# A change to a kernel

A Trainium2 kernel in raw Bass. Each change is traced through the code before it is run; then its result is given, and at the end why.

## The inputs

From the reference program:

~~~python
D_MODEL = 2048
BATCH = 1
SEQ = 256
DEPTH = 1
HEAD_DIM = 128
MIX_WIDTH = D_MODEL
N_HEADS = MIX_WIDTH // HEAD_DIM
N_HEADS_MOBA = N_HEADS // 2
N_HEADS_DIL = N_HEADS - N_HEADS_MOBA
W_MOBA = N_HEADS_MOBA * HEAD_DIM
W_DIL = N_HEADS_DIL * HEAD_DIM
QKV_SPLITS = (W_MOBA, 2 * W_MOBA, 3 * W_MOBA, 3 * W_MOBA + W_DIL, 3 * W_MOBA + 2 * W_DIL)
ROT_DIM = HEAD_DIM // 4
ROPE_THETA = 500000.0
MOBA_BLOCK = 256
MOBA_TOPK = 3
MOBA_QCHUNK = 32
DIL_PAIRS = ((128, 1), (512, 4), (2048, 16))
DIL_BLOCK = 128
D_FF = 4 * D_MODEL
CONV_WIDTH = 3
RMS_EPS = 1e-6
SCALE = HEAD_DIM ** -0.5
NEG = -1e30
kernel_name = 'hymba_moba_dilated_convffn_block'
_drawn_inputs = setup_inputs
def setup_inputs(seed: int = 0) -> dict:
    key = jax.random.key(seed)
    ks = jax.random.split(key, 14)
    f32 = jnp.float32
    def nrm(k, shape, scale):
        return jax.random.normal(k, shape, f32) * scale
    def gain(k, n):
        return 1.0 + 0.02 * jax.random.normal(k, (DEPTH, n), f32)
    return {
        'x': jax.random.normal(ks[0], (BATCH, SEQ, D_MODEL), f32),
        'positions': jnp.broadcast_to(jnp.arange(SEQ, dtype=jnp.int32), (BATCH, SEQ)),
        'attn_pre_g': gain(ks[1], D_MODEL),
        'w_qkv': nrm(ks[2], (DEPTH, D_MODEL, 3 * MIX_WIDTH), D_MODEL ** -0.5),
        'moba_out_g': gain(ks[3], W_MOBA),
        'dil_out_g': gain(ks[4], W_DIL),
        'w_o': nrm(ks[5], (DEPTH, MIX_WIDTH, D_MODEL), MIX_WIDTH ** -0.5),
        'attn_post_g': gain(ks[6], D_MODEL),
        'ffn_pre_g': gain(ks[7], D_MODEL),
        'w_gate': nrm(ks[8], (DEPTH, D_MODEL, D_FF), D_MODEL ** -0.5),
        'w_up': nrm(ks[9], (DEPTH, D_MODEL, D_FF), D_MODEL ** -0.5),
        'conv_w': nrm(ks[10], (DEPTH, CONV_WIDTH, D_FF), CONV_WIDTH ** -0.5),
        'conv_b': nrm(ks[11], (DEPTH, D_FF), 0.01),
        'w_down': nrm(ks[12], (DEPTH, D_FF, D_MODEL), D_FF ** -0.5),
        'ffn_post_g': gain(ks[13], D_MODEL),
    }
def setup_inputs(seed=0):
    import zlib
    import numpy as np
    out = dict(_drawn_inputs(seed))
    spreads = {}
    factors = {'moba_out_g': 17.632,
     'dil_out_g': 16.813,
     'attn_post_g': 3.406,
     'ffn_pre_g': 3.417,
     'conv_b': 24.02,
     'ffn_post_g': 16.659}
    for name, (base, spread) in spreads.items():
        noise = np.random.default_rng([zlib.crc32(name.encode()), seed]).standard_normal(out[name].shape)
        drawn = base * np.exp(spread * noise) if base else spread * noise
        out[name] = __import__('jax').numpy.asarray(drawn.astype(out[name].dtype))
    for name, factor in factors.items():
        out[name] = (out[name] * factor).astype(out[name].dtype)
    return out
~~~

## The kernel

This version passes the check below. Parts that the changes do not touch are left out, as marked.

~~~python
from contextlib import ExitStack
import concourse.bass as bass
from concourse import mybir
ALU = mybir.AluOpType
ACT = mybir.ActivationFunctionType
AX_X = mybir.AxisListType.X
F32 = mybir.dt.float32
F32R = mybir.dt.float32r
I32 = mybir.dt.int32
P = 128
SEQ = 256
D = 2048
# ... lines 13 to 17 left out
TT = SEQ // P
KT = D // P
FT = DFF // P
CHUNK = 512
# ... lines 22 to 25 left out
RING = 4
CHUNK_UNITS = KT // 2
QUAD_UNITS = 3 * CHUNK_UNITS
OUT_CHUNKS = D // CHUNK
O_START = QUADS * QUAD_UNITS
O_UNITS = OUT_CHUNKS * CHUNK_UNITS
F_START = O_START + O_UNITS
F_ITERS = DFF // CHUNK
F_UNITS = 2 * CHUNK_UNITS
D_START = F_START + F_ITERS * F_UNITS
# ... lines 36 to 39 left out
EPS = 1e-6
# ... lines 41 to 48 left out
class Chain:
    def __init__(self, eng, sem):
        self.eng, self.sem, self.base, self.n = eng, sem, 0, 0
    def link(self, ins):
        ins.then_inc(self.sem, 1)
        self.n += 1
    def settle(self):
        self.eng.wait_ge(self.sem, self.base + self.n)
# ... lines 57 to 65 left out
def layer_kernel(nc, x, positions, attn_pre_g, w_qkv, moba_dil_g, w_o, attn_post_g, ffn_pre_g,
                 w_gate, w_up, conv, w_down, ffn_post_g, identity, score_mask, key_count,
                 rope_cols, out):
    with ExitStack() as ctx:
# ... lines 70 to 77 left out
        resid = sb("resid", [P, TT, D])
        hT = sb("hT", [P, KT, 2, SEQ], F32R)
        hT_hi, hT_lo = hT[:, :, 0, :], hT[:, :, 1, :]
# ... lines 81 to 83 left out
        ident = sb("ident", [P, P])
        ones = sb("ones", [P, P])
        diag = sb("diag", [P, TT, P])
        post_g = sb("post_g", [P, D])
        ffn_g = sb("ffn_g", [P, D])
# ... lines 89 to 97 left out
        sumsq = sb("sumsq", [P, TT])
        var = sb("var", [P, TT])
        rms_row = sb("rms_row", [P, TT])
        y_sumsq = sb("y_sumsq", [P, TT, OUT_CHUNKS])
        x_sumsq = sb("x_sumsq", [P, TT, OUT_CHUNKS])
        group_row = sb("group_row", [P, TT])
        chunk_trash = sb("chunk_trash", [P, CHUNK])
# ... lines 105 to 110 stand in the diff
        arena = sb("arena", [P, ARENA // 4])
        arena_at = nc.sbuf_base - ARENA
        plan = {"at": 0}
        def place(name, shape, dt=F32, at=None):
            if at is not None:
                plan["at"] = at
            size = 4
            for n in shape[1:]:
                size *= n
            t = nc.alloc_sbuf_tensor_at(name, shape, dt, offset=arena_at + plan["at"])
            plan["at"] += size
            assert plan["at"] <= ARENA, (name, plan["at"])
            return t
        mixT_hi = place("mixT_hi", [P, KT, SEQ], F32R, at=0)
        mixT_lo = place("mixT_lo", [P, KT, SEQ], F32R)
        oT = place("oT", [P, HEADS, SEQ])
        qT = place("qT", [P, CT, SEQ])
        kT = place("kT", [P, CT, SEQ])
        V = place("V", [P, TT, CHUNK])
        masked = place("masked", [P, KEYS])
# ... lines 131 to 137 stand in the diff
        count_t = place("count_t", [P, 2, KEYS])
        row_max = sb("row_max", [P, TT])
        neg_max = sb("neg_max", [P, TT])
        den = sb("den", [P, TT])
        rden = sb("rden", [P, TT])
        y_gain = place("y_gain", [P, TT, D], at=48 * KIB)
        aT = place("aT", [P, FT, SEQ], at=0)
# ... lines 145 to 149 left out
        trash = place("trash", [P, TT, D], at=0)
        y_out = place("y_out", [P, TT, D], at=0)
        square_out = place("square_out", [P, TT * OUT_CHUNKS, CHUNK])
        angle = place("angle", [ROT, SEQ], at=48 * KIB)
# ... lines 154 to 156 left out
        X_PARTS = ((0, 256), (256, 512), (512, 1024), (1024, 1536), (1536, 2048))
        OPENING, WARM_UP = 3, 8
        table_warm = sb("table_warm", [P, 1])
        psum = ctx.enter_context(nc.psum_tensor("psum", [P, 8 * CHUNK], F32))
        bank = [psum[:, b * CHUNK:(b + 1) * CHUNK] for b in range(8)]
        Q_BANK, V_BANK, WARM_BANK, S_BANK, O_BANK = 0, 2, 5, 6, 7
# ... lines 163 to 165 left out
        PAIR_BANKS = ((0, 1), (2, 3), (4, 5), (0, 1))
        FIRST_K_BANKS = ((4, 5), (6, 7))
        HEAD_ORDER = tuple((part, 2 * pair + h) for pair in range(2) for part in range(2) for h in range(2))
        HEAD_PLACE = {head: place for place, head in enumerate(HEAD_ORDER)}
        FIRST_HEAD_AT = (12, 13, 16, 17, 18, 19, 20, 21)
# ... lines 171 to 176 stand in the diff
            return bank[UP_BANKS[kk if b == 0 else (b + 1) % 4]]
        s_x = [sem(f"x_loaded{q}") for q in range(len(X_PARTS))]
        s_open_w = [sem(f"opening_weights_left_half{n}") for n in range(OPENING)]
        s_open_hi = sem("opening_w_hi_left_half_ready")
        s_open_lo = sem("opening_w_lo_left_half_ready")
# ... lines 182 to 193 left out
        s_front_xT = sem("front_k_tiles_transposed")
        s_front_hi = sem("front_hT_hi_ready")
        s_front_lo = sem("front_hT_lo_ready")
        s_hT_hi = sem("hT_hi_ready")
        s_hT_lo = sem("hT_lo_ready")
        s_resid = sem("resid_updated")
        s_sumsq = sem("sumsq_ready")
        s_var = sem("var_ready")
# ... lines 202 to 225 left out
        s_sq_sum = sem("squares_added")
# ... lines 227 to 230 left out
        s_y_sq = sem("y_squared")
# ... lines 232 to 251 left out
        o_units = ([(c, kp) for c in range(OUT_CHUNKS) for kp in range(HALF)]
                   + [(c, kp) for c in range(OUT_CHUNKS) for kp in range(HALF, CHUNK_UNITS)])
        o_last = {c: max(m for m, (cc, _) in enumerate(o_units) if cc == c) for c in range(OUT_CHUNKS)}
# ... lines 255 to 257 left out
        LAST_CHUNK_AT = (OUT_CHUNKS - 1) * HALF
        GROUP_B_AT = OUT_CHUNKS * HALF
# ... lines 260 to 273 left out
        def y_done(c):
            return O_START + o_last[c] + 1
        def gate_done(i):
            return i * F_UNITS + (F_START + CHUNK_UNITS)
        def up_done(i):
# ... lines 279 to 285 stand in the diff
        qkv_rows = w_qkv.rearrange("(k p) n -> p k n", p=P)
        o_rows = w_o.rearrange("(k p) n -> p k n", p=P)
        gate_rows = w_gate.rearrange("(k p) n -> p k n", p=P)
        up_rows = w_up.rearrange("(k p) n -> p k n", p=P)
        down_rows = w_down.rearrange("(k p) n -> p k n", p=P)
        block = ctx.enter_context(nc.Block())
        @block.sync
        def _(sp):
# ... lines 294 to 297 left out
            def load_x(q):
                cs = slice(*X_PARTS[q])
                sp.dma_start(resid[:, :, cs], x_rows[:, :, cs]).then_inc(s_x[q], 16)
# ... lines 301 to 303 left out
            def load_quad(i):
                def at(part):
# ... lines 306 to 308 left out
                for n in range(QUAD_UNITS):
# ... lines 310 to 319 left out
                    elif n < 2 * CHUNK_UNITS:
                        part, pair = PAIR_PHASES[n // PAIR_UNITS] if not first else (1, n // PAIR_UNITS - 2)
                        kq = n % PAIR_UNITS
                        load(rnd, s, qkv_rows[:, 4 * kq:4 * kq + 4, bass.ds(at(part) + pair * PAIR, PAIR)], 4)
                    else:
                        kp = n % CHUNK_UNITS
                        load(rnd, s, qkv_rows[:, 2 * kp:2 * kp + 2, bass.ds(at(2), CHUNK)], 2)
# ... lines 327 to 332 left out
            sp.dma_start(ident[:, :], identity).then_inc(s_ident, 16)
# ... lines 334 to 338 left out
            sp.dma_start(post_g[:, :], attn_post_g.to_broadcast((P, D))).then_inc(s_post_g, 16)
# ... lines 340 to 343 left out
            def load_ffn(i):
                for n in range(F_UNITS):
                    rows = gate_rows if n < CHUNK_UNITS else up_rows
                    kp = n % CHUNK_UNITS
                    load(i * (F_UNITS // RING) + F_START // RING + n // RING, n % RING,
                         rows[:, 2 * kp:2 * kp + 2, bass.ds(i * CHUNK, CHUNK)], 2)
            load_ffn(0)
            sp.dma_start(ffn_g[:, :], ffn_post_g.to_broadcast((P, D))).then_inc(s_ffn_g, 16)
# ... lines 352 to 358 left out
            for t in range(TT):
                for c in (0, 2):
                    sp.wait_ge(s_res, t * OUT_CHUNKS + c + 1)
                    sp.dma_start(out_rows[:, t, c * CHUNK:(c + 1) * CHUNK],
                                 y_out[:, t, c * CHUNK:(c + 1) * CHUNK]).then_inc(s_store, 16)
            sp.wait_ge(s_store, 16 * OUT_CHUNKS * TT)
        @block.scalar
        def _(act):
# ... lines 367 to 381 left out
            def opening_row_high(k):
                act.wait_ge(s_open_xT, k + 1)
                kk = k % 2
                nc.scalar.activation(hT_hi[:, k, :], opening_bank(k // 2, kk)[:, kk * SEQ:(kk + 1) * SEQ],
                                     ACT.Copy, scale=cols[:, k:k + 1]).then_inc(s_hT_hi, 1)
            def residual_high(b, done, gain):
                act.wait_ge(s_xT, done + b + 1)
                for kk in range(2):
                    k = 2 * b + kk
# ... lines 391 to 400 stand in the diff
                    act.wait_ge(s_resid, resid_done(c, t))
                cs = slice(c * CHUNK, (c + 1) * CHUNK)
                nc.scalar.activation(trash[:, t, cs], resid[:, t, cs], ACT.Square,
                                     accum_out=x_sumsq[:, t, c:c + 1]).then_inc(s_sumsq, 1)
# ... lines 405 to 411 stand in the diff
                                                 bias=neg_max[:, t:t + 1]).then_inc(s_exp, 1)
                    if n == at[h] + 7:
                        act.wait_ge(s_pT, g + 1)
                        nc.scalar.copy(pT[:, :], bank[O_BANK][:, 0:KEYS]).then_inc(s_pT_out, 1)
                    if n == at[h] + 8:
# ... lines 417 to 424 stand in the diff
                c = cross_count(i, place)
                if not (isinstance(i, int) and i == 0 and c < 2):
                    act.wait_ge(s_qk_sum, c - 1)
                nc.scalar.copy(gate_cross[place % 2][:, :],
                               bank[head_bank(i, place)][:, SEQ:2 * SEQ]).then_inc(s_qk_cross, 1)
            def v_rows(i):
                act.wait_ge(s_used, v_done(i))
                for t in range(TT):
                    nc.scalar.activation(V[:, t, :], bank[V_BANK + t][:, :], ACT.Copy,
# ... lines 434 to 486 left out
            def y_squares(c, t, b, signal):
                wait_from(act, signal, c * TT + t)
                nc.scalar.activation(chunk_trash[:, :], bank[b][:, :], ACT.Square,
                                     accum_out=y_sumsq[:, t, c:c + 1]).then_inc(signal, 1)
            for m in range(O_UNITS):
# ... lines 492 to 497 left out
                for c in range(OUT_CHUNKS - 1):
                    if m == min(o_last[c] + 4, O_UNITS - 1):
                        act.wait_ge(s_used, y_done(c))
                        for t in range(TT):
                            y_squares(c, t, 2 * c + t, s_y_sq)
            def high_parts_ahead(n0, n1):
                for n in range(n0, n1):
                    high_part((F_START + n) // RING, n % RING)
            c = OUT_CHUNKS - 1
            act.wait_ge(s_y_first, 1)
            y_squares(c, 0, 2 * c, s_y_sq)
            high_parts_ahead(0, 2)
            for k in range(FRONT):
                front_row_high(0, k)
            act.wait_ge(s_used, y_done(c))
            y_squares(c, 1, 2 * c + 1, s_y_sq)
            high_parts_ahead(2, RING - 1)
            for k in range(FRONT):
                front_row_high(1, k)
            resid_waits[0] = True
            def gate_cross_out(i, n):
# ... lines 519 to 524 left out
                nc.scalar.copy(gate_cross[j % 2][:, :],
                               bank[GATE_BANKS[j]][:, SEQ:2 * SEQ]).then_inc(s_gate_cross, 1)
            def up_cross_out(i, n):
# ... lines 528 to 533 left out
                nc.scalar.copy(up_cross[j % 2][:, :],
                               bank[UP_BANKS[j]][:, SEQ:2 * SEQ]).then_inc(s_up_cross, 1)
# ... lines 536 to 543 left out
            for n in range(F_UNITS):
                if FRONT // 2 <= n < KT // 2:
                    residual_high(n, KT // 2 - OPENING - FRONT // 2, KT)
                if n == 1:
                    high_parts_ahead(RING - 1, RING)
                if 2 <= n < KT // 2:
# ... lines 550 to 557 stand in the diff
            def ffn(i):
                for n in range(F_UNITS):
                    high_part(i * (F_UNITS // RING) + F_START // RING + n // RING, n % RING)
                    up_cross_out(i - 1, n)
                    gate_cross_out(i, n)
# ... lines 563 to 584 left out
            def down_squares(b):
                act.wait_ge(s_down, b + 1)
                nc.scalar.activation(square_out[:, b, :], bank[b][:, :], ACT.Square,
                                     accum_out=y_sumsq[:, b // OUT_CHUNKS, b % OUT_CHUNKS:b % OUT_CHUNKS + 1]
                                     ).then_inc(s_d_sq, 1)
            act.wait_ge(s_up_out, FT)
            for b in range(TT * OUT_CHUNKS):
                down_squares(b)
            for t in range(TT):
                for c in (1, 3):
                    act.wait_ge(s_res, t * OUT_CHUNKS + c + 1)
# ... lines 596 to 598 left out
        def _(pool):
# ... lines 600 to 602 left out
            nc.gpsimd.memset(sq_sum[0][:, :], 0.0).then_inc(s_sq_sum, 1)
            nc.gpsimd.memset(sq_sum[1][:, :], 0.0).then_inc(s_sq_sum, 1)
            pool.wait_ge(s_sq_sum, 2)
            pool.wait_ge(s_half, 1)
            def inverse_root(k, dst=rms_row):
                pool.wait_ge(s_var, k + 1)
                nc.gpsimd.tensor_tensor(dst[:, :], var[:, :], minus_half[:, :], ALU.pow).then_inc(s_rms, 1)
            inverse_root(0)
            pool.wait_ge(s_table, 1)
            def rotate(idx, t, h):
                sh = shuffled[h % 2]
                pool.wait_ge(s_shuf, idx + 1)
                chain.link(nc.gpsimd.tensor_tensor(t[0:ROT, h, :], t[0:ROT, h, :], rope_cos[:, :], ALU.mult))
                chain.link(nc.gpsimd.tensor_tensor(sh[:, :], sh[:, :], rope_sin[:, :], ALU.mult))
                chain.settle()
                nc.gpsimd.tensor_tensor(t[0:ROT, h, :], t[0:ROT, h, :], sh[:, :], ALU.add).then_inc(s_rope, 1)
            def add_squares(i, h, group):
# ... lines 620 to 626 stand in the diff
                    if group is not None and place in (0, 3, 4, 6):
                        add_squares(i, (0, 3, 4, 6).index(place), group)
                    rotate(i * (2 * CT) + place, (qT, kT)[part], h)
            rotate_quad(0, None)
            with pool.Fori(1, QUADS - 1) as i:
# ... lines 632 to 639 left out
            def inverse_root_of(t, k):
                pool.wait_ge(s_var, k + 1)
                nc.gpsimd.tensor_tensor(rms_row[:, t:t + 1], var[:, t:t + 1], minus_half[:, t:t + 1],
# ... lines 643 to 646 left out
            def scale_gelu(i, j):
                pool.wait_ge(s_gelu, i * CT + j + 1)
                nc.gpsimd.tensor_tensor(act_g[:, j, :], act_g[:, j, :], rms_bc[:, :],
                                        ALU.mult).then_inc(s_gelu_rms, 1)
# ... lines 651 to 657 left out
        def _(dve):
            chain = Chain(dve, s_dve)
            def low_part(rnd, s):
                dve.wait_ge(s_hi, 4 * rnd + s + 1)
                wait_from(dve, s_used, 4 * rnd + s - 3)
                nc.vector.tensor_tensor(w_lo[s][:, :], stage[s][:, :], w_hi[s][:, :].bitcast(F32),
                                        ALU.subtract).then_inc(s_lo, 1)
# ... lines 665 to 672 left out
            def opening_row_low(k):
                kk = k % 2
                dve.wait_ge(s_hT_hi, k + 1)
                nc.vector.scalar_tensor_tensor(
                    out=hT_lo[:, k, :], in0=opening_bank(k // 2, kk)[:, kk * SEQ:(kk + 1) * SEQ],
                    scalar=cols[:, k:k + 1], in1=hT_hi[:, k, :].bitcast(F32),
                    op0=ALU.mult, op1=ALU.subtract).then_inc(s_hT_lo, 1)
            def residual_low(b, done, gain):
                for kk in range(2):
                    k = 2 * b + kk
                    dve.wait_ge(s_hT_hi, done + (k if b == 0 else 2 * b + 1) + 1)
                    nc.vector.scalar_tensor_tensor(
                        out=hT_lo[:, k, :], in0=rows_bank(b, kk)[:, kk * SEQ:(kk + 1) * SEQ],
# ... lines 686 to 696 stand in the diff
                chain.link(nc.vector.tensor_reduce(sumsq[:, t0:t1], parts[:, t0:t1, :], AX_X, ALU.add))
                chain.settle()
            def mean_square_of(t):
                nc.vector.tensor_scalar(var[:, t:t + 1], sumsq[:, t:t + 1], 1.0 / D, EPS,
                                        ALU.mult, ALU.add).then_inc(s_var, 1)
            def mean_square(width):
                nc.vector.tensor_scalar(var[:, :], sumsq[:, :], 1.0 / width, EPS,
                                        ALU.mult, ALU.add).then_inc(s_var, 1)
            def diagonals(k, factor=rms_row):
                dve.wait_ge(s_rms, k + 1)
                for t in range(TT):
                    nc.vector.tensor_scalar(diag[:, t, :], ident[:, :], factor[:, t:t + 1], None,
                                            ALU.mult).then_inc(s_diag, 1)
            def keep_broadcast(k, dst, b):
                dve.wait_ge(s_bc, k + 1)
                nc.vector.tensor_copy(dst[:, :], bank[b][:, 0:SEQ]).then_inc(s_bc_copied, 1)
            dve.wait_ge(s_cols, 16)
            dve.wait_ge(s_ident, 16)
            def angles():
                dve.wait_ge(s_rope_in, 32)
                chain.link(nc.vector.tensor_copy(turns[:, :], pos_i[:, :]))
                chain.settle()
                chain.link(nc.vector.tensor_scalar(angle[:, :], turns[:, :], rope_c[:, 0:1], None, ALU.mult))
                chain.settle()
                chain.link(nc.vector.tensor_scalar(turns[:, :], angle[:, :], 0.15915494309189535, ROUND_MAGIC,
                                                   ALU.mult, ALU.add))
                chain.settle()
                chain.link(nc.vector.tensor_scalar(turns[:, :], turns[:, :], ROUND_MAGIC, None, ALU.subtract))
                chain.settle()
            def reduced_angles():
                for part in TWO_PI_PARTS:
                    chain.link(nc.vector.scalar_tensor_tensor(out=angle[:, :], in0=turns[:, :], scalar=-part,
                                                              in1=angle[:, :], op0=ALU.mult, op1=ALU.add))
                    chain.settle()
            def sine_inputs():
                chain.link(nc.vector.tensor_scalar(angle[:, :], angle[:, :], PI, -PI, ALU.min, ALU.max))
                chain.settle()
                chain.link(nc.vector.scalar_tensor_tensor(out=cos_arg[:, :], in0=angle[:, :], scalar=-1.0,
                                                          in1=angle[:, :], op0=ALU.mult, op1=ALU.max))
                chain.settle()
                nc.vector.tensor_scalar(cos_arg[:, :], cos_arg[:, :], -1.0, 1.5707963267948966,
                                        ALU.mult, ALU.add).then_inc(s_angle, 1)
            def sign_sines():
                dve.wait_ge(s_sin, 2)
                nc.vector.tensor_scalar(rope_sin[:, :], rope_sin[:, :], rope_c[:, 1:2], None,
                                        ALU.mult).then_inc(s_table, 1)
            def attend(i, n, at, group):
                for h in range(CT):
                    g = i * CT + (h - CT)
                    if n == at[h] + 4:
                        dve.wait_ge(s_score, g + 1)
                        chain.link(nc.vector.tensor_tensor(masked[:, :], bank[S_BANK][:, 0:KEYS],
                                                           mask_t[:, group, :], ALU.add))
                        chain.settle()
                        for t, (a, b) in enumerate(((0, P), (P, KEYS))):
                            chain.link(nc.vector.tensor_reduce(row_max[:, t:t + 1], masked[:, a:b], AX_X,
                                                               ALU.max))
                        chain.settle()
                        nc.vector.tensor_scalar(neg_max[:, :], row_max[:, :], -SCALE, None,
                                                ALU.mult).then_inc(s_max, 1)
                    if n == at[h] + 5:
# ... lines 758 to 760 left out
                        for t, (a, b) in enumerate(((0, P), (P, KEYS))):
                            chain.link(nc.vector.tensor_tensor_reduce(
                                probs[:, a:b], exps[:, a:b],
                                count_t[:, group, a:b],
                                1.0, 0.0, ALU.mult, ALU.add, den[:, t:t + 1]))
                        chain.settle()
                        chain.link(nc.vector.reciprocal(rden[:, :], den[:, :]))
                        chain.settle()
                        for t, (a, b) in enumerate(((0, P), (P, KEYS))):
                            nc.vector.tensor_scalar(probs[:, a:b], probs[:, a:b], rden[:, t:t + 1], None,
                                                    ALU.mult).then_inc(s_prob, 1)
            def take_head(i, place):
# ... lines 773 to 777 left out
                if first and part == 0:
                    nc.vector.tensor_tensor(t[:, h, :], bank[Q_BANK + h // 2][:, (h % 2) * SEQ:(h % 2 + 1) * SEQ],
                                            rms_bc[:, :], ALU.mult).then_inc(left, 1)
                else:
                    c = cross_count(i, place)
                    dve.wait_ge(s_qk_cross, c + 1)
                    nc.vector.tensor_tensor(t[:, h, :], bank[head_bank(i, place)][:, 0:SEQ],
                                            gate_cross[place % 2][:, :], ALU.add).then_inc(s_qk_sum, 1)
                    dve.wait_ge(s_qk_sum, c + 1)
                    nc.vector.tensor_tensor(t[:, h, :], t[:, h, :], rms_bc[:, :], ALU.mult).then_inc(left, 1)
# ... lines 788 to 793 left out
            def group_stats(g):
                dve.wait_ge(s_ssq, g + 1)
                nc.vector.tensor_scalar(var[:, :], bank[O_BANK][:, SSQ_COL:SSQ_COL + TT], 1.0 / GROUP_W, EPS,
                                        ALU.mult, ALU.add).then_inc(s_var, 1)
            def mix_heads(half):
                for k in range(half * CT, (half + 1) * CT):
                    nc.vector.scalar_tensor_tensor(out=oT[:, k, :], in0=oT[:, k, :],
                                                   scalar=cols[:, 2 * KT + k:2 * KT + k + 1],
                                                   in1=group_bc[:, :], op0=ALU.mult,
                                                   op1=ALU.mult).then_inc(s_mix, 1)
# ... lines 804 to 808 left out
            def quad(i):
                first = isinstance(i, int) and i == 0
                last = isinstance(i, int) and i == QUADS - 1
                for n in range(QUAD_UNITS):
# ... lines 813 to 827 left out
                    if first and OPENING - 1 <= n < KT // 2:
                        low_part((n + 1) // RING, (n + 1) % RING)
                    if first and n == KT // 2 - 1:
                        low_part((n + 2) // RING, (n + 2) % RING)
                    if not first or n > KT // 2 + 1:
                        low_part(i * (QUAD_UNITS // RING) + n // RING, n % RING)
# ... lines 834 to 841 left out
                    if first and n == 9:
                        dve.wait_ge(s_sumsq, TT * OUT_CHUNKS)
                        add_up(x_sumsq)
                        mean_square(D)
# ... lines 846 to 869 left out
            def take_y(c, t, k):
                dve.wait_ge(s_y_sq, k + 1)
                nc.vector.tensor_tensor(y_gain[:, t, c * CHUNK:(c + 1) * CHUNK], bank[2 * c + t][:, :],
                                        post_g[:, c * CHUNK:(c + 1) * CHUNK], ALU.mult).then_inc(s_y_out, 1)
            dve.wait_ge(s_post_g, 16)
            for m in range(O_UNITS):
# ... lines 876 to 880 left out
                low_part((O_START + m) // RING, m % RING)
# ... lines 882 to 888 left out
                for c in range(OUT_CHUNKS - 1):
# ... lines 890 to 892 left out
            def add_y(c, t, a=0, b=CHUNK):
                cs = slice(c * CHUNK + a, c * CHUNK + b)
                nc.vector.scalar_tensor_tensor(out=resid[:, t, cs], in0=y_gain[:, t, cs],
                                               scalar=rms_row[:, t:t + 1], in1=resid[:, t, cs],
                                               op0=ALU.mult, op1=ALU.add).then_inc(s_resid, 1)
            c = OUT_CHUNKS - 1
            dve.wait_ge(s_y_sq, c * TT + 1)
            add_up(y_sumsq, 0, 1)
            mean_square_of(0)
            take_y(c, 0, c * TT)
            dve.wait_ge(s_rms, 4)
            dve.wait_ge(s_y_out, c * TT + 1)
            add_y(0, 0)
            low_part(F_START // RING, 0)
# ... lines 907 to 920 stand in the diff
                    return
                f = i * CT + j
                gate, acc = gates[j % 2], conv_acc[j % 2]
                def col(w):
# ... lines 925 to 931 left out
                nc.vector.tensor_tensor(gate[:, :], bank[GATE_BANKS[j]][:, 0:SEQ], gate_cross[j % 2][:, :],
                                        ALU.add).then_inc(s_gate_out, 1)
                dve.wait_ge(s_gate_out, f + 1)
                chain.link(nc.vector.tensor_tensor(gate[:, :], gate[:, :], rms_bc[:, :], ALU.mult))
                chain.settle()
                chain.link(nc.vector.tensor_scalar(acc[:, :], gate[:, :], col(2), col(3), ALU.mult, ALU.add))
                chain.settle()
                chain.link(nc.vector.scalar_tensor_tensor(out=acc[:, 1:SEQ], in0=gate[:, 0:SEQ - 1], scalar=col(1),
                                                          in1=acc[:, 1:SEQ], op0=ALU.mult, op1=ALU.add))
                chain.settle()
                nc.vector.scalar_tensor_tensor(out=acc[:, 2:SEQ], in0=gate[:, 0:SEQ - 2], scalar=col(0),
                                               in1=acc[:, 2:SEQ], op0=ALU.mult, op1=ALU.add).then_inc(s_conv, 1)
            def take_up(i, n):
# ... lines 945 to 952 left out
                nc.vector.tensor_tensor(up_sum[:, :], bank[UP_BANKS[j]][:, 0:SEQ], up_cross[j % 2][:, :],
                                        ALU.add).then_inc(s_up_sum, 1)
                dve.wait_ge(s_up_sum, f + 1)
                dve.wait_ge(s_gelu_rms, f + 1)
                nc.vector.tensor_tensor(aT[:, bass.ds(f, 1), :], up_sum[:, :],
                                        act_g[:, j, :], ALU.mult).then_inc(s_up_out, 1)
            for n in range(F_UNITS):
                if n < KT // 2:
                    if n == 7:
                        dve.wait_ge(s_sumsq, 2 * TT * OUT_CHUNKS)
                        add_up(x_sumsq)
                        mean_square(D)
                    if n >= FRONT // 2:
# ... lines 966 to 988 stand in the diff
                if n > KT // 2 + 1:
                    low_part((F_START + n) // RING, n % RING)
                take_gate(0, n)
            def ffn(i):
                for n in range(F_UNITS):
                    low_part(i * (F_UNITS // RING) + F_START // RING + n // RING, n % RING)
# ... lines 995 to 1001 left out
            def down(i):
                for n in range(D_UNITS):
# ... lines 1004 to 1011 left out
                    low_part(i * (D_UNITS // RING) + D_START // RING + n // RING, n % RING)
# ... lines 1013 to 1015 left out
            def take_down(b):
                t, cs = b // OUT_CHUNKS, slice(b % OUT_CHUNKS * CHUNK, (b % OUT_CHUNKS + 1) * CHUNK)
                nc.vector.tensor_tensor(y_out[:, t, cs], bank[b][:, :], ffn_g[:, cs],
                                        ALU.mult).then_inc(s_d_out, 1)
            def finish_rows(t):
                last = (t + 1) * OUT_CHUNKS - 1
                for b in range(t * OUT_CHUNKS, last):
# ... lines 1023 to 1025 left out
                add_up(y_sumsq, t, t + 1)
                mean_square_of(t)
# ... lines 1028 to 1030 left out
                for c in range(OUT_CHUNKS):
                    cs = slice(c * CHUNK, (c + 1) * CHUNK)
                    nc.vector.scalar_tensor_tensor(out=y_out[:, t, cs], in0=y_out[:, t, cs],
                                                   scalar=rms_row[:, t:t + 1], in1=resid[:, t, cs],
                                                   op0=ALU.mult, op1=ALU.add).then_inc(s_res, 1)
# ... lines 1036 to 1039 left out
        def _(pe):
            def stay_warm(products, b=WARM_BANK):
                for _ in range(products):
                    nc.tensor.matmul(bank[b][:, 0:P], ones[:, :], ones[:, :], start=True, stop=True)
            def transpose_rows(b, t):
                for kk in range(2):
                    k = 2 * b + kk
                    ins = nc.tensor.transpose(rows_bank(b, kk)[:, kk * SEQ + t * P:kk * SEQ + (t + 1) * P],
                                              resid[:, t, k * P:(k + 1) * P], ident[:, :])
                return ins
            def transpose_residual(b, b_done):
                if b >= 3:
                    pe.wait_ge(s_hT_lo, b_done + 2 * max(b - 4, 0) + 2)
# ... lines 1053 to 1060 stand in the diff
                    ins = nc.tensor.matmul(bank[b][:, t * P:(t + 1) * P], ones[:, :], diag[:, t, :],
                                           start=True, stop=True)
                ins.then_inc(s_bc, 1)
            def opening_transposes(k):
                kk = k % 2
                for t in range(TT):
                    ins = nc.tensor.transpose(
                        opening_bank(k // 2, kk)[:, kk * SEQ + t * P:kk * SEQ + (t + 1) * P],
                        resid[:, t, k * P:(k + 1) * P], ident[:, :])
                ins.then_inc(s_open_xT, 1)
            def opening_products(n, kk, a, b, start=False):
                for j in range(CT):
                    o = bank[Q_BANK + j // 2][:, (j % 2) * SEQ:(j % 2 + 1) * SEQ]
                    w = slice(kk * CHUNK + j * P, kk * CHUNK + (j + 1) * P)
# ... lines 1075 to 1077 left out
            def opening_half(n, kk):
                pe.wait_ge(s_hT_hi, 2 * n + kk + 1)
                pe.wait_ge((s_open_hi, s_hi)[kk], n + 1)
                opening_products(n, kk, w_hi, hT_hi, n == 0 and kk == 0)
                pe.wait_ge((s_open_lo, s_lo)[kk], n + 1)
                opening_products(n, kk, w_lo, hT_hi)
                pe.wait_ge(s_hT_lo, 2 * n + kk + 1)
                return opening_products(n, kk, w_hi, hT_lo)
            def column_unit(rnd, s, kp, first_bank):
                pe.wait_ge(s_lo, 4 * rnd + s + 1)
                for kk in range(2):
                    k = 2 * kp + kk
                    for j in range(CT):
                        o = bank[first_bank + j // 2][:, (j % 2) * SEQ:(j % 2 + 1) * SEQ]
                        w = slice(kk * CHUNK + j * P, kk * CHUNK + (j + 1) * P)
                        nc.tensor.matmul(o, w_hi[s][:, w], hT_lo[:, k, :], start=(k == 0 and j % 2 == 0),
                                         stop=False, skip_group_check=True)
                        nc.tensor.matmul(o, w_hi[s][:, w], hT_hi[:, k, :], start=False,
                                         stop=False, skip_group_check=True)
                        ins = nc.tensor.matmul(o, w_lo[s][:, w], hT_hi[:, k, :], start=False,
                                               stop=(k == KT - 1), skip_group_check=True)
                ins.then_inc(s_used, 1)
            def pair_unit(rnd, s, kq, banks):
                pe.wait_ge(s_lo, 4 * rnd + s + 1)
                for kk in range(4):
                    k = 4 * kq + kk
                    for j in range(2):
                        w = slice(kk * PAIR + j * P, kk * PAIR + (j + 1) * P)
                        nc.tensor.matmul(bank[banks[j]][:, :], w_hi[s][:, w], hT[:, k, :, :],
                                         start=(k == 0), stop=False, skip_group_check=True)
                    for j in range(2):
                        w = slice(kk * PAIR + j * P, kk * PAIR + (j + 1) * P)
                        ins = nc.tensor.matmul(bank[banks[j]][:, SEQ:2 * SEQ], w_lo[s][:, w],
                                               hT_hi[:, k, :], start=False, stop=(k == KT - 1),
                                               skip_group_check=True)
                ins.then_inc(s_used, 1)
            def split_unit(rnd, s, kp, banks):
                pe.wait_ge(s_lo, 4 * rnd + s + 1)
                for kk in range(2):
                    k = 2 * kp + kk
                    for j0 in range(0, CT, 2):
                        for j in range(j0, j0 + 2):
                            w = slice(kk * CHUNK + j * P, kk * CHUNK + (j + 1) * P)
                            nc.tensor.matmul(bank[banks[j]][:, :], w_hi[s][:, w], hT[:, k, :, :],
                                             start=(k == 0), stop=False, skip_group_check=True)
                        for j in range(j0, j0 + 2):
                            w = slice(kk * CHUNK + j * P, kk * CHUNK + (j + 1) * P)
                            ins = nc.tensor.matmul(bank[banks[j]][:, SEQ:2 * SEQ], w_lo[s][:, w],
                                                   hT_hi[:, k, :], start=False, stop=(k == KT - 1),
                                                   skip_group_check=True)
                ins.then_inc(s_used, 1)
            def front_wide(n, t):
                pe.wait_ge(s_hi, F_START + n + 1)
                ts = slice(t * P, (t + 1) * P)
                for kk in range(2):
                    k = 2 * n + kk
                    pe.wait_ge(s_front_lo, t * FRONT + k + 1)
                    for j in range(CT):
                        o = bank[GATE_BANKS[j]].rearrange("p (a n) -> p a n", a=2)[:, :, ts]
                        nc.tensor.matmul(o, w_hi[n][:, kk * CHUNK + j * P:kk * CHUNK + (j + 1) * P],
                                         hT[:, k, :, ts], start=(k == 0 and t == 0), stop=False,
                                         skip_group_check=True)
            def front_narrow(n):
                pe.wait_ge(s_lo, F_START + n + 1)
                for kk in range(2):
                    for j in range(CT):
                        ins = nc.tensor.matmul(bank[GATE_BANKS[j]][:, SEQ:2 * SEQ],
                                               w_lo[n][:, kk * CHUNK + j * P:kk * CHUNK + (j + 1) * P],
                                               hT_hi[:, 2 * n + kk, :], start=False, stop=False,
                                               skip_group_check=True)
                ins.then_inc(s_used, 1)
            def row_unit(rnd, s, kp, banks, hi, lo, last, tiles=range(TT)):
                pe.wait_ge(s_lo, 4 * rnd + s + 1)
                for kk in range(2):
                    k = 2 * kp + kk
                    w = slice(kk * CHUNK, (kk + 1) * CHUNK)
                    for t in tiles:
                        ts = slice(t * P, (t + 1) * P)
# ... lines 1156 to 1165 left out
            def group_squares(g):
                pe.wait_ge(s_sq_sum, (g + 1) * GROUP_HEADS + 2)
# ... lines 1168 to 1205 left out
            def quad(i):
                first = isinstance(i, int) and i == 0
                last = isinstance(i, int) and i == QUADS - 1
                for n in range(QUAD_UNITS):
# ... lines 1210 to 1243 left out
                    else:
                        row_unit(rnd, s, kp, V_BANK, hT_hi, hT_lo, kp == CHUNK_UNITS - 1)
# ... lines 1246 to 1253 left out
                    if last and n == 2:
                        broadcast(1, O_BANK)
# ... lines 1256 to 1264 left out
            stay_warm(4)
# ... lines 1266 to 1288 left out
            for t in range(TT):
                for m in range(O_UNITS - HALF, O_UNITS):
                    c, kp = o_units[m]
                    ins = row_unit((O_START + m) // RING, m % RING, kp, 2 * c, mixT_hi, mixT_lo,
                                   m == o_last[c], (t,))
# ... lines 1294 to 1317 stand in the diff
                for n in range(F_UNITS):
                    if first and n < FRONT // 2:
                        continue
                    if first and n < KT // 2:
                        pe.wait_ge(s_hT_lo, KT - FRONT + 2 * n + 2)
                    if not first and n == 0:
                        pe.wait_ge(s_gate_out, i * CT)
                    if first and n == CHUNK_UNITS:
                        pe.wait_ge(s_hT_lo, 2 * KT - FRONT)
# ... lines 1327 to 1329 left out
                    split_unit(i * (F_UNITS // RING) + F_START // RING + n // RING, n % RING,
                               n % CHUNK_UNITS, (GATE_BANKS, UP_BANKS)[n // CHUNK_UNITS])
# ... lines 1332 to 1338 left out
            def down_rows_of(n, t, first, cols=range(2)):
                kk, half, s, k = n // 4, n % 4 // 2, n % RING, n % 2
                ts = slice(t * P, (t + 1) * P)
                for a, w in ((a_lo, w_hi), (a_hi, w_lo), (a_hi, w_hi)):
                    for c in cols:
                        ins = nc.tensor.matmul(
                            bank[t * OUT_CHUNKS + 2 * half + c], a[kk][:, k, ts],
# ... lines 1346 to 1396 left out
    return np.eye(P, dtype=np.float32), mask, count.astype(np.float32), rope
# ... lines 1398 to 1430 left out
~~~

## The check

Each version is built for the chip and then run in the instruction-level simulator with its race detector on. The run must end, and the outputs must be finite and agree with the reference within bounds. A version can fail by a data race, a semaphore race, a deadlock, NaN or inf, wrong values, a read of memory that it has not written, or a refusal by the build. The simulator fills memory that was never written with NaN and refuses most reads of bytes that still belong to an earlier tile.

## Change 1, to the kernel above

~~~diff
--- before.py
+++ after.py
@@ -105,6 +105,7 @@
         gate_cross = [sb(f"gate_cross{s}", [P, SEQ]) for s in range(2)]
         up_cross = [sb(f"up_cross{s}", [P, SEQ]) for s in range(2)]
         up_sum = sb("up_sum", [P, SEQ])
+        o_sq = up_cross
         KIB = 1024
         ARENA = 80 * KIB
         align(128)
@@ -131,7 +132,6 @@
         exps = place("exps", [P, KEYS])
         probs = place("probs", [P, KEYS])
         pT = place("pT", [P, KEYS])
-        o_sq = place("o_sq", [P, SEQ])
         sq_sum = [place(f"sq_sum{g}", [P, SEQ]) for g in range(2)]
         shuffled = [place(f"shuffled{s}", [ROT, SEQ]) for s in range(2)]
         mask_t = place("mask_t", [P, 2, KEYS])
@@ -171,6 +171,8 @@
         HEAD_AT = (10, 11, 14, 15, 18, 19, 20, 21)
         GATE_BANKS, UP_BANKS = (0, 1, 4, 5), (2, 3, 6, 7)
         SSQ_COL = KEYS
+        def front_bank(t, k):
+            return bank[UP_BANKS[(0, 1, 2, 2 if t == 0 else 3)[k]]]
         def opening_bank(b, kk):
             return bank[(2, 3, 6, 7, 4, 5)[2 * b + kk]]
         def rows_bank(b, kk):
@@ -279,7 +281,7 @@
             return i * F_UNITS + (F_START + F_UNITS)
         FRONT = 4
         def resid_done(c, t):
-            return 1 + 2 * t if c == 0 else 2 + 2 * c + t
+            return 1 + FRONT * t if c == 0 else FRONT + 2 * c + t
         DOWN_DONE = D_START + D_ITERS * D_UNITS
         x_rows = x.rearrange("(t p) d -> p t d", p=P)
         out_rows = out.rearrange("(t p) d -> p t d", p=P)
@@ -391,10 +393,9 @@
                     nc.scalar.activation(hT_hi[:, k, :], rows_bank(b, kk)[:, kk * SEQ:(kk + 1) * SEQ],
                                          ACT.Copy, scale=cols[:, gain + k:gain + k + 1]).then_inc(s_hT_hi, 1)
             def front_row_high(t, k):
-                b, kk = k // 2, k % 2
-                act.wait_ge(s_front_xT, 2 * t + b + 1)
-                cs = slice(kk * SEQ + t * P, kk * SEQ + (t + 1) * P)
-                nc.scalar.activation(hT_hi[:, k, t * P:(t + 1) * P], rows_bank(b, kk)[:, cs],
+                act.wait_ge(s_front_xT, t * FRONT + k + 1)
+                cs = slice(k % 2 * SEQ + t * P, k % 2 * SEQ + (t + 1) * P)
+                nc.scalar.activation(hT_hi[:, k, t * P:(t + 1) * P], front_bank(t, k)[:, cs],
                                      ACT.Copy, scale=cols[:, KT + k:KT + k + 1]).then_inc(s_front_hi, 1)
             def residual_sumsq(t, c):
                 if resid_waits[0]:
@@ -405,7 +406,7 @@
             def attend(i, n, at):
                 for h in range(CT):
                     g = i * CT + (h - CT)
-                    if n == at[h] + 4:
+                    if n == at[h] + 5:
                         act.wait_ge(s_max, g + 1)
                         for t, (a, b) in enumerate(((0, P), (P, KEYS))):
                             nc.scalar.activation(exps[:, a:b], masked[:, a:b], ACT.Exp, scale=SCALE,
@@ -417,8 +418,8 @@
                         act.wait_ge(s_pv, g + 1)
                         nc.scalar.copy(oT[:, bass.ds(g, 1), :],
                                        bank[O_BANK][:, 0:SEQ]).then_inc(s_o_out, 1)
-                        act.wait_ge(s_sq_sum, g + 2)
-                        nc.scalar.activation(o_sq[:, :], bank[O_BANK][:, 0:SEQ],
+                        act.wait_ge(s_sq_sum, g + 1)
+                        nc.scalar.activation(o_sq[h % 2][:, :], bank[O_BANK][:, 0:SEQ],
                                              ACT.Square).then_inc(s_o_out, 1)
             def head_cross(i, place):
                 act.wait_ge(s_used, head_done(i, place))
@@ -550,8 +551,8 @@
                     high_parts_ahead(n + 2, n + 3)
                 if n > KT // 2 + 1:
                     high_parts_ahead(n, n + 1)
-                for t, k in ((), ((0, 0), (1, 0)), ((0, 1), (1, 1)), (), ((0, 2), (1, 2)), (),
-                             ((0, 3), (1, 3)))[n] if n < 7 else ():
+                for t, k in ((), ((0, 0), (1, 0)), ((0, 1), (1, 1)), ((0, 2),), ((1, 2),), ((0, 3),),
+                             ((1, 3),))[n] if n < 7 else ():
                     residual_sumsq(t, k)
                 gate_cross_out(0, n)
                 ffn_gelu(0, n)
@@ -620,7 +621,7 @@
                 g = i * CT + (h - CT)
                 pool.wait_ge(s_o_out, 2 * g + 2)
                 pool.wait_ge(s_sq_sum, g + 2)
-                nc.gpsimd.tensor_tensor(sq_sum[group][:, :], sq_sum[group][:, :], o_sq[:, :],
+                nc.gpsimd.tensor_tensor(sq_sum[group][:, :], sq_sum[group][:, :], o_sq[h % 2][:, :],
                                         ALU.add).then_inc(s_sq_sum, 1)
             def rotate_quad(i, group):
                 for place, (part, h) in enumerate(HEAD_ORDER):
@@ -686,11 +687,10 @@
                         scalar=cols[:, gain + k:gain + k + 1], in1=hT_hi[:, k, :].bitcast(F32),
                         op0=ALU.mult, op1=ALU.subtract).then_inc(s_hT_lo, 1)
             def front_row_low(t, k):
-                b, kk = k // 2, k % 2
-                dve.wait_ge(s_front_hi, t * FRONT + (k if b == 0 else FRONT - 1) + 1)
-                cs, ts = slice(kk * SEQ + t * P, kk * SEQ + (t + 1) * P), slice(t * P, (t + 1) * P)
+                dve.wait_ge(s_front_hi, t * FRONT + (k if k < 2 or t == 1 else FRONT - 1) + 1)
+                cs, ts = slice(k % 2 * SEQ + t * P, k % 2 * SEQ + (t + 1) * P), slice(t * P, (t + 1) * P)
                 nc.vector.scalar_tensor_tensor(
-                    out=hT_lo[:, k, ts], in0=rows_bank(b, kk)[:, cs],
+                    out=hT_lo[:, k, ts], in0=front_bank(t, k)[:, cs],
                     scalar=cols[:, KT + k:KT + k + 1], in1=hT_hi[:, k, ts].bitcast(F32),
                     op0=ALU.mult, op1=ALU.subtract).then_inc(s_front_lo, 1)
             def add_up(parts, t0=0, t1=TT):
@@ -907,14 +907,23 @@
             low_part(F_START // RING, 1)
             for k in range(FRONT):
                 front_row_low(0, k)
+            dve.wait_ge(s_y_sq, OUT_CHUNKS * TT - 1)
+            chain.link(nc.vector.tensor_reduce(sumsq[:, 1:2], y_sumsq[:, 1, 0:OUT_CHUNKS - 1], AX_X, ALU.add))
+            chain.settle()
+            chain.link(nc.vector.tensor_scalar(sumsq[:, 1:2], sumsq[:, 1:2], 1.0 / D, EPS, ALU.mult, ALU.add))
+            chain.settle()
             dve.wait_ge(s_y_sq, OUT_CHUNKS * TT)
-            add_up(y_sumsq, 1, 2)
-            mean_square_of(1)
+            nc.vector.scalar_tensor_tensor(out=var[:, 1:2], in0=y_sumsq[:, 1, OUT_CHUNKS - 1:OUT_CHUNKS],
+                                           scalar=1.0 / D, in1=sumsq[:, 1:2],
+                                           op0=ALU.mult, op1=ALU.add).then_inc(s_var, 1)
             take_y(c, 1, c * TT + 1)
             dve.wait_ge(s_rms, 5)
             dve.wait_ge(s_y_out, OUT_CHUNKS * TT)
-            add_y(0, 1, 0, CHUNK // 2)
-            add_y(0, 1, CHUNK // 2, CHUNK)
+            add_y(0, 1, 0, P)
+            add_y(0, 1, P, 2 * P)
+            add_y(0, 1, 2 * P, 3 * P)
+            front_row_low(1, 0)
+            add_y(0, 1, 3 * P, 4 * P)
             def take_gate(i, n):
                 j = n - 11
                 if not 0 <= j < CT:
@@ -966,23 +975,22 @@
                         residual_low(n, KT - FRONT, KT)
                     if n == 7:
                         diagonals(5)
+                        low_part((F_START + n + 1) // RING, (n + 1) % RING)
                         low_part((F_START + n + 2) // RING, (n + 2) % RING)
                     if n == 0:
-                        for k in range(FRONT):
+                        for k in range(1, FRONT):
                             front_row_low(1, k)
                         add_y(1, 0)
                         add_y(1, 1)
-                    if n == 1:
-                        low_part(F_START // RING, 2)
+                    if n == 4:
+                        add_y(3, 0)
+                    if 1 <= n < 7:
+                        low_part((F_START + n + 1) // RING, (n + 1) % RING)
                     if n == 2:
-                        low_part(F_START // RING, RING - 1)
                         add_y(2, 0)
                         add_y(2, 1)
                     if n == 4:
-                        add_y(3, 0)
                         add_y(3, 1)
-                    if 2 <= n < 7:
-                        low_part((F_START + n + 2) // RING, (n + 2) % RING)
                 if n == 9:
                     keep_broadcast(3, rms_bc, S_BANK)
                     dve.wait_ge(s_bc_copied, 4)
@@ -1053,8 +1061,9 @@
                 for t in range(TT):
                     ins = transpose_rows(b, t)
                 ins.then_inc(s_xT, 1)
-            def front_transposes(t, b):
-                transpose_rows(b, t).then_inc(s_front_xT, 1)
+            def front_transpose(t, k):
+                nc.tensor.transpose(front_bank(t, k)[:, k % 2 * SEQ + t * P:k % 2 * SEQ + (t + 1) * P],
+                                    resid[:, t, k * P:(k + 1) * P], ident[:, :]).then_inc(s_front_xT, 1)
             def broadcast(k, b):
                 pe.wait_ge(s_diag, (k + 1) * TT)
                 for t in range(TT):
@@ -1294,24 +1303,24 @@
                     if t == 1 and m == O_UNITS - HALF + 1:
                         pe.wait_ge(s_y_out, OUT_CHUNKS * TT - 1)
                         pe.wait_ge(s_resid, resid_done(0, 0))
-                        for b in range(FRONT // 2):
-                            front_transposes(0, b)
+                        for k in range(FRONT):
+                            front_transpose(0, k)
                 if t == 0:
                     ins.then_inc(s_y_first, 1)
             for n in range(FRONT // 2):
                 front_wide(n, 0)
             pe.wait_ge(s_y_out, OUT_CHUNKS * TT)
-            stay_warm(2, UP_BANKS[3])
-            for b in range(FRONT // 2):
-                pe.wait_ge(s_resid, resid_done(0, 1) - 1 + b)
-                front_transposes(1, b)
             stay_warm(3, UP_BANKS[3])
+            for k in range(FRONT):
+                pe.wait_ge(s_resid, 2 + k)
+                front_transpose(1, k)
             def transpose_updated(b):
                 pe.wait_ge(s_resid, resid_done(b // 2, 1))
                 transpose_residual(b, KT - FRONT)
             for n in range(FRONT // 2):
                 front_wide(n, 1)
                 front_narrow(n)
+                pe.wait_ge(s_front_lo, TT * FRONT)
                 transpose_updated(n + 2)
             def ffn(i):
                 first = isinstance(i, int) and i == 0
~~~

### Trace

1. The hunks in order.
 - `o_sq = up_cross`: a pair of [P, SEQ] buffers replaces the arena slot. `sq_sum`, `shuffled`, `mask_t` and `count_t` move down 1 KiB.
 - `front_bank(t, k)`: new bank choice for the front transposes.
 - `resid_done`: new `s_resid` counts.
 - `front_row_high`: waits `t * FRONT + k + 1` on `s_front_xT` and reads `front_bank`.
 - `attend` on Scalar: exp moves from +4 to +5. The square waits `g + 1` and writes `o_sq[h % 2]`.
 - `residual_sumsq` schedule over n = 1..6.
 - `add_squares` reads `o_sq[h % 2]`.
 - `front_row_low`: new waits and bank.
 - Vector tail: mean square of t=1 in parts, four quarter `add_y`, `front_row_low(1, 0)` early.
 - Vector FFN opening: `low_part` one unit later, `add_y(3, 0)` reordered.
 - Tensor: `front_transpose` per k; waits `2 + k`; new wait `s_front_lo >= TT * FRONT`.

2. Arena. `mixT_hi`, `mixT_lo` and `oT` take 48 KiB; `qT`, `kT` and `V` reach 60 KiB; `masked`, `exps`, `probs` and `pT` reach 66 KiB. `sq_sum` now starts at 66 KiB, above where `y_gain` (48 to 64 KiB) ends. `trash`, `y_out` and `square_out` lie below 32 KiB. The tiles of lines 145 to 149 are not printed; FFN tiles there would be written after the output projection, long after `group_squares` consumed `sq_sum`. No overlap shows.

3. Is the alias to `up_cross` safe? `s_sq_sum` counts two memsets, then one per add. The square of head g waits g+1, so adds through g-2 are done.
 - g=0: needs 1, from a memset; buffer 0 is fresh.
 - g=2: needs 3, so add 0 is done; buffer 0 is free.
 - g=7: needs 8, so adds 0..5 are done; buffer 1 was last used by g=5.

 Pool reads after `s_o_out >= 2g+2`, and h%2 equals g%2 because CT is 4. `up_cross_out` writes in the FFN, behind the group statistics and output projection. Closed.

4. Exp at +5. Vector writes `masked` at +4 and waits for exp at +5. The next head's `masked` write at its own +4 comes no earlier than this head's +5, since heads are visited in order. Scalar's next exp waits `s_max`, issued behind Vector's read of `exps`. No cycle appears in the printed lines.

5. `s_resid`. `add_y(0,0)` gives 1, the four quarters give 2 to 5, then (1,0)=6, (1,1)=7, (2,0)=8, (2,1)=9, (3,0)=10, (3,1)=11. `resid_done` gives 1, 5, 6, 7, 8, 9, 10, 11. Tensor waits 2+k for quarter k, which covers exactly columns kP to (k+1)P. Scalar waits 8 at n=3 and 11 at n=6; Vector delivers them at n=2 and n=4, before its `s_sumsq` wait at n=7. This agrees.

6. Low parts. Units 0 and 1 come early, n=1..6 give 2..7, n=7 gives 8 and 9, and n>9 gives its own. Each follows in order, and Scalar's high parts run at least one unit ahead. No hang.

7. Mean square of t=1. `s_y_sq >= 7` covers indices 1, 3 and 5, which are chunks 0..2 of t=1. The reduction over those three, then /D+EPS, then the last chunk/D after the count 8, give the same mean. Each dependent step settles. Values agree.

8. Banks for t=1: `UP_BANKS` is (2,3,6,7), so k=0..3 use 2, 3, 6 and 7. Tensor overwrites them after `front_wide` waited for `s_front_lo` 4, and bank 7 after `s_y_out` 8. Vector's `front_row_low(1, k)` waits 4+k+1 high parts; Scalar's next part is in another bank. `transpose_updated(2)` writes bank 7 after `s_front_lo >= 8`. All of t=1 is separated by bank or by wait.

9. Banks for t=0: the tuple gives 2, 3, 6, 6. Bank 7 still receives chunk 3 of t=1, so k=2 and k=3 share bank 6, at columns 0:128 and 256:384. The writes follow `s_y_out >= 7`, so chunk 3 of t=0 has left bank 6. Is the bank protected between the two transposes? Tensor runs
 `for k in range(FRONT): front_transpose(0, k)`
 with no wait between k=2 and k=3, each raising `s_front_xT`: 1, 2, 3, 4.

10. Scalar runs `act.wait_ge(s_front_xT, t * FRONT + k + 1)`. For t=0, k=2 that is 3. The count 3 arrives when transpose k=2 completes, while transpose k=3 into bank 6 may still be running. Scalar then reads `front_bank(0, 2)`, bank 6, all partitions. The wait for 4 comes only at `front_row_high(0, 3)`, after this read. No other wait orders Scalar's read against Tensor's second write: Tensor waits on nothing from Scalar there. The removed code raised the semaphore once per pair, after both transposes of the bank.

11. The bytes differ, but the Trainium skill's PSUM page states that a TensorE write and a ScalarE read of one bank and quadrant at the same time raise `PSUM_COLLISION`, disjoint columns included, with semaphores needed per bank. Vector is guarded: `FRONT - 1` makes it wait for all four high parts at t=0, k≥2. Scalar's wait has no such clause.

12. Could Scalar's own queue close it? Scalar first copies k=0 and k=1, which takes time, so k=3 would often have finished. That is timing, not an order; the semaphore graph leaves the pair open.

13. Weighing: counts, arena and arithmetic hold. The only open place is bank 6 at t=0, Tensor's k=3 transpose against Scalar's k=2 copy, unordered on every schedule though likely apart in time. The forecast is a PSUM bank race; a pass remains possible if the checker judges only by actual overlap.

Verdict before the run: it fails with a data race (chance of passing: 36 in 100).

### Result

The version failed with a data race.

~~~text
PsumBankConflict: PSUM bank conflict (core 0): Activation READ(psum) and the earlier PE WRITE(psum) both use PSUM bank 6, partitions 0-31, and nothing orders them: the earlier instruction is PE instruction #2030 and engine Activation is only synchronized with PE instructions through #2029.
Prior Instruction I-6139 :  PE Matmult out=[dt.float32@psum_set+3328:[[4096, 128], [1, 128]]] in=[dt.float32@ident_set:[[128, 128], [1, 128]], dt.float32@resid_set+384:[[4096, 128], [1, 128]]] start_tensor_calc=True stop_tensor_calc=True is_transpose=True tile_size=(128, 128) tile_position=(0, 0)  update:S[front_k_tiles_transposed]++1
Current Instruction I-1439 : ACT Activation wait:S[front_k_tiles_transposed]>=3 out=[dt.float32r@hT_set+1024:[[8192, 128], [1, 128]]] in=[dt.float32@psum_set+3072:[[4096, 128], [1, 128]], 0, dt.float32@cols_set+18:[[48, 128], [1, 1]], 0] func=ActivationFunctionType.Copy  update:S[front_hT_hi_ready]++1
~~~

## Trying a fix

Step 10 found it. Activation's `S[front_k_tiles_transposed]>=3` is t=0, k=2; the prior PE Matmult is k=3, with resid offset 384 and psum offset 3328. Both use bank 6. The wait must count both transposes of the shared bank, as `front_row_low` does for high parts.

~~~diff
--- before.py
+++ after.py
@@ -394,5 +394,5 @@
                                          ACT.Copy, scale=cols[:, gain + k:gain + k + 1]).then_inc(s_hT_hi, 1)
             def front_row_high(t, k):
-                act.wait_ge(s_front_xT, t * FRONT + k + 1)
+                act.wait_ge(s_front_xT, t * FRONT + (k if k < 2 or t == 1 else FRONT - 1) + 1)
                 cs = slice(k % 2 * SEQ + t * P, k % 2 * SEQ + (t + 1) * P)
                 nc.scalar.activation(hT_hi[:, k, t * P:(t + 1) * P], front_bank(t, k)[:, cs],
~~~

At t=0, k=2 and k=3 now wait for 4, after PE's last write to bank 6. PE issues all four transposes with no wait on Scalar between them, so the larger count is reachable. At t=1 banks 2, 3, 6 and 7 differ and keep their own counts. Vector is already guarded. The remaining risk is a hidden fault in the reordered FFN opening, partly in left-out lines. Chance of passing: 87 in 100.

The patched version passed the check.

The run confirms that the new count removes the conflict and that no other fault shows; the patched version was not run on a chip. The patch cures the fault and gives up only the overlap of Scalar's k=2 read with Tensor's k=3 transpose at t=0. The forecast's "PE's last write to bank 6" holds for t=0 only: `front_transpose(1, 2)` writes it again, after `front_wide` waited for Vector.

## Why change 1 failed

The deciding rule is the one on the Trainium skill's PSUM page: a TensorE write and a ScalarE read in one bank and quadrant need an order, even at disjoint columns. Before change 1, `s_front_xT` rose once per `transpose_rows` pair, after both transposes of the pair. For k=2 and k=3, which share bank 6, Scalar's wait thus covered both.

On a chip. By that page an overlap raises `PSUM_COLLISION` and can corrupt the read; whether the two overlap in time here was not run.

The trace in hindsight. The forecast before the run was right. Steps 9 to 11 decided it.

Step 6 is false in "Scalar's high parts run at least one unit ahead": at n=7 `high_parts_ahead(n + 2, n + 3)` makes unit 9 while Vector's low parts there are 8 and 9, and for n above 9 both use unit n. `dve.wait_ge(s_hi, ...)` in `low_part` still orders them, and its finding of no hang stands.

Steps 2, 3 and 4 partly rested on left-out lines: the later arena tiles, `up_cross_out`, and Vector's wait for exp at +5. The patched version passes with those parts unchanged. Step 13's doubt about judging by overlap is settled: the message reports missing order.

To carry over. When transposes that were signalled once per pair are signalled one by one, check for each reader that every Tensor write into the same bank and quadrant, not only into the columns it reads, is ordered against the read: before it by the reader's wait, or after it by a wait of Tensor.
